# A change to a kernel

A Trainium2 kernel in Tile. Each change is traced through the code before it is run; then its result is given, and at the end why.

## The inputs

From the reference program:

~~~python
D_MODEL = 2048
BATCH = 1
SEQ = 512
DEPTH = 1
CTX_LEN = 256
GRID_W = 64
D_MIX = D_MODEL
GLA_HEADS = 4
GLA_WIDTH = D_MIX // 2
GLA_DV = GLA_WIDTH // GLA_HEADS
GLA_DK = GLA_DV // 2
GLA_QK = GLA_HEADS * GLA_DK
GATE_RANK = 16
GATE_NORMALIZER = 16.0
CHUNK = 64
FOURIER_WIDTH = D_MIX - GLA_WIDTH
FOURIER_GROUPS = 8
FOURIER_GROUP_DIM = FOURIER_WIDTH // FOURIER_GROUPS
N_EXPERTS = 16
CAPACITY_FACTOR = 2
D_EXPERT = D_MODEL // 2
EPS = 1e-6
PROJ_WIDTH = 2 * GLA_QK + 2 * GLA_WIDTH + 2 * GATE_RANK + FOURIER_WIDTH
SPLIT_POINTS = (GLA_QK, 2 * GLA_QK, 2 * GLA_QK + GLA_WIDTH, 2 * GLA_QK + 2 * GLA_WIDTH,
                2 * GLA_QK + 2 * GLA_WIDTH + GATE_RANK, 2 * GLA_QK + 2 * GLA_WIDTH + 2 * GATE_RANK)
kernel_name = 'hybrid_gla_fnet_ec_moe_diffusion_block'
_drawn_inputs = setup_inputs
def setup_inputs(seed: int = 0) -> dict:
    key = jax.random.key(seed)
    ks = jax.random.split(key, 24)
    nrm = lambda k, shape, s: jax.random.normal(k, shape, jnp.float32) * s
    D, L = DEPTH, D_MODEL
    return {
        'x': nrm(ks[0], (BATCH, SEQ, D_MODEL), 1.0),
        'c': nrm(ks[1], (BATCH, D_MODEL), 1.0),
        'ctx': nrm(ks[2], (BATCH, CTX_LEN, D_MODEL), 1.0),
        'c_ctx': nrm(ks[3], (D_MODEL,), 1.0),
        'w_ada': nrm(ks[4], (D, D_MODEL, 6 * D_MODEL), D_MODEL ** -0.5),
        'b_ada': nrm(ks[5], (D, 6 * D_MODEL), 0.02),
        'norm1_g': 1.0 + nrm(ks[6], (D, D_MODEL), 0.02),
        'w_in': nrm(ks[7], (D, D_MODEL, PROJ_WIDTH), D_MODEL ** -0.5),
        'w_a2_f': nrm(ks[8], (D, GATE_RANK, GLA_QK), GATE_RANK ** -0.5),
        'b_a2_f': nrm(ks[9], (D, GLA_QK), 0.1),
        'w_a2_b': nrm(ks[10], (D, GATE_RANK, GLA_QK), GATE_RANK ** -0.5),
        'b_a2_b': nrm(ks[11], (D, GLA_QK), 0.1),
        'gla_norm_g': 1.0 + nrm(ks[12], (D, GLA_WIDTH), 0.02),
        'w_out': nrm(ks[13], (D, D_MIX, D_MODEL), D_MIX ** -0.5),
        'norm2_g': 1.0 + nrm(ks[14], (D, D_MODEL), 0.02),
        'w_router': nrm(ks[15], (D, D_MODEL, N_EXPERTS), D_MODEL ** -0.5),
        'w_e_gate': nrm(ks[16], (D, N_EXPERTS, D_MODEL, D_EXPERT), D_MODEL ** -0.5),
        'w_e_up': nrm(ks[17], (D, N_EXPERTS, D_MODEL, D_EXPERT), D_MODEL ** -0.5),
        'w_e_down': nrm(ks[18], (D, N_EXPERTS, D_EXPERT, D_MODEL), D_EXPERT ** -0.5),
        'final_norm_g': 1.0 + nrm(ks[19], (D_MODEL,), 0.02),
    }
def setup_inputs(seed=0):
    import zlib
    import numpy as np
    out = dict(_drawn_inputs(seed))
    spreads = {}
    factors = {'gla_norm_g': 4.304, 'norm2_g': 2.76, 'final_norm_g': 2.906}
    for name, (base, spread) in spreads.items():
        noise = np.random.default_rng([zlib.crc32(name.encode()), seed]).standard_normal(out[name].shape)
        drawn = base * np.exp(spread * noise) if base else spread * noise
        out[name] = __import__('jax').numpy.asarray(drawn.astype(out[name].dtype))
    for name, factor in factors.items():
        out[name] = (out[name] * factor).astype(out[name].dtype)
    return out
~~~

## The kernel

This version passes the check below. Parts that the changes do not touch are left out, as marked.

~~~python
import concourse.bass as bass
import concourse.tile as tile
from concourse import mybir
F32 = mybir.dt.float32
F32R = mybir.dt.float32r
U32 = mybir.dt.uint32
AF = mybir.ActivationFunctionType
OP = mybir.AluOpType
AX = mybir.AxisListType
PSUM = bass.MemoryType.PSUM
D = 2048
L = 512
LC = 256
NK = 16
NH = 4
NE = 16
EPS = 1e-6
C_ID, C_SEL2, C_SEL4, C_SEL16, C_IOTA, C_ONES, C_TOP = 0, 128, 130, 134, 150, 214, 350
C_F8, C_SCAN, C_MF, C_MB, C_FOLD, C_F, C_S8, C_ALL = 342, 350, 1118, 1246, 1374, 1470, 3297, 3881
F_CT, F_ST, F_ROW, F_CC, F_SC, F_K64, F_ALL = 0, 514, 1026, 1283, 1411, 1539, 1827
FW0 = 48
RD = (3.4, 4.6)
AD = (4.0, 2.5)
FD = (2.5, 1.8)
LD = (3.0, 7.0)
YD = (2.0, 3.0, 3.0, 5.0, 2.0, 1.0, 2.0, 2.0, 2.0)
class Background:
    def __init__(self):
        self.now = 0.0
        self.gens = []
    def add(self, g, delay=0.0):
        self.gens.append([self.now + delay, g])
    def step(self, e):
        try:
            e[0] = max(e[0], self.now - 3.0) + next(e[1])
        except StopIteration:
            self.gens.remove(e)
    def tick(self, us):
        self.now += us
        for e in list(self.gens):
            while e in self.gens and e[0] <= self.now:
                self.step(e)
    def has(self, g):
        return any(e[1] is g for e in self.gens)
    def force(self):
        self.step(next(e for e in self.gens if not e[1].gi_running))
    def drain(self, g=None):
        for e in list(self.gens):
            if g is None or e[1] is g:
                while e in self.gens:
                    self.step(e)
class Slots:
    def __init__(self, pool, name, n, shape, bg):
        self.pool, self.shape, self.bg, self.made, self.of = pool, shape, bg, 0, {}
        self.free = [f"{name}{i}" for i in range(n)]
    def get(self):
        while not self.free:
            self.bg.force()
        tag = self.free.pop(0)
        t = self.pool.tile(self.shape, F32, tag=tag, name=f"{tag}_{self.made}")
        self.made += 1
        self.of[id(t)] = (tag, t)
        return t
    def put(self, *ps):
        for p in ps:
            self.free.append(self.of.pop(id(p))[0])
def build(tc, nc, a, out):
    with tc.tile_pool(name="sb", bufs=1) as sb, tc.tile_pool(name="ps", bufs=1, space=PSUM) as pp, \
            tc.manual_schedule():
        body(tc, nc, a, out, sb, pp)
def body(tc, nc, a, out, sb, pp):
    sync, act, dve, pe, pool = nc.sync, nc.scalar, nc.vector, nc.tensor, nc.gpsimd
    bg = Background()
    PG = Slots(sb, "pg", 24, [128, 2048], bg)
    BK = Slots(pp, "bank", 8, [128, 512], bg)
    TP = sb.tile([128, 4, 512], F32, name="tp")
    tpi = [0]
    def tmp():
        tpi[0] = (tpi[0] + 1) % 4
        return TP[:, tpi[0], :]
    cst = sb.tile([128, C_TOP], F32, name="cst")
    ident = cst[:, C_ID:C_ID + 128]
    sel2 = cst[:, C_SEL2:C_SEL2 + 2]
    sel4 = cst[:, C_SEL4:C_SEL4 + 4]
    sel16 = cst[:, C_SEL16:C_SEL16 + 16]
    iota1 = cst[:, C_IOTA:C_IOTA + 64]
    ones = cst[:, C_ONES:C_ONES + 128]
    one1 = cst[:, C_ONES:C_ONES + 1]
    fold8 = cst[:, C_F8:C_F8 + 8]
    vrows = sb.tile([128, 128], F32, name="vrows")
    grows = sb.tile([40, 128], F32, name="grows")
    cols = sb.tile([128, 168], F32, name="cols")
    spad = sb.tile([128, NK, 32], F32, name="spad")
    scol = sb.tile([128, NK], F32, name="scol")
    epst = sb.tile([128, 1], F32, name="epst")
    s1 = sb.tile([128, NK, 2], F32, name="s1")
    h1 = sb.tile([128, NK, 2], F32, name="h1")
    a2 = sb.tile([128, NK], F32, name="a2")
    b2 = sb.tile([128, NK], F32, name="b2")
    gc = sb.tile([128, 2, NK], F32, name="gc")
    wr = sb.tile([128, NK, 16], F32, name="wr")
    h256 = sb.tile([128, NK, 2], F32, name="h256").bitcast(F32R)
    dT = sb.tile([128, 4, 2], F32, name="dt").bitcast(F32R)
    u64t = sb.tile([128, 24], F32, name="u64t")
    gngh = sb.tile([128, 8], F32, name="gngh")
    st = sb.tile([128, 64], F32, name="st")
# ... lines 107 to 109 left out
    def v3(p, k):
        return p.rearrange("p (k n) -> p k n", k=k)
    X = [PG.get() for _ in range(4)]
    XC = [PG.get() for _ in range(2)]
# ... lines 114 to 121 left out
    for i, v in ((0, "norm1_g"), (16, "norm2_g"), (32, "gla_norm_g")):
        act.dma_start(grows[i:min(i + 16, 40), :], a[v][0].rearrange("(r p) -> r p", p=128))
    pool.memset(spad, 0.0)
    pool.memset(epst, EPS)
    class Stream:
        def __init__(self, chunks, folded, depth=2):
            self.chunks, self.folded, self.hd = chunks, folded, depth
            self.rawp = PG.get()
            self.parts, self.nl, self.ns, self.nf = {}, 0, 0, 0
            self.fw, self.ahead = None, False
        def raw(self, j):
            return self.rawp[:, (j % 2) * 1024:(j % 2) * 1024 + 1024]
        def load(self, q=act):
            if self.nl < len(self.chunks) and self.nl < (max(self.ns, self.nf) if self.ns in self.folded else self.ns) + 2:
                q.dma_start(self.raw(self.nl), self.chunks[self.nl])
                self.nl += 1
        def fold(self, j):
            if j in self.folded and self.nf <= j:
                while self.nl <= j:
                    self.load()
                r, f = self.raw(j), self.fw[j % 2]
                dve.tensor_add(f[:, :512], r[:, :512], r[:, 512:])
                pool.tensor_sub(f[:, 512:], r[:, :512], r[:, 512:])
                self.nf = j + 1
        def split(self):
            n = self.ns
            self.load()
            self.fold(n)
            if self.ahead and n + 1 in self.folded:
                self.load()
                self.fold(n + 1)
                self.load()
            src = self.fw[n % 2] if n in self.folded else self.raw(n)
            p = PG.get()
            act.activation(p[:, :1024].bitcast(F32R), src, AF.Copy)
            dve.tensor_sub(p[:, 1024:].bitcast(F32R), src, p[:, :1024])
            self.parts[n] = p
            self.ns += 1
        def take(self, j):
            while self.ns < min(j + self.hd, len(self.chunks)):
                self.split()
            w = self.parts[j].rearrange("p (s k n) -> p s k n", s=2, k=2).bitcast(F32R)
            return w[:, 0], w[:, 1]
        def done(self, j):
            PG.put(self.parts.pop(j))
    W0 = 64
    ws = Stream([a["w_in"][i] for i in range(W0)] + [a["w_out"][i] for i in range(32)],
                set(range(FW0, W0)) | {W0 + 8 * c + j for c in range(4) for j in range(4, 8)})
    ada_list = [(g, v, q) for g in range(8) for v in range(2) for q in range(2)]
    ada_pages = {}
    ada_next = [0]
    def pump_ada(n):
        while ada_next[0] < len(ada_list) and len(ada_pages) < n:
            g, v, q = k = ada_list[ada_next[0]]
            p = PG.get()
            sync.dma_start(p, a["w_ada1"][g, v, q])
            ada_pages[k] = p
            ada_next[0] += 1
# ... lines 180 to 183 left out
    bsh1, bsc1, bg1, bsh2, bsc2, bg2 = (cols[:, 16 * i:16 * i + 16] for i in range(6))
    n1c, n2c, gng = cols[:, 128:144], cols[:, 144:160], cols[:, 160:168]
    def vectors():
        b = BK.get()
        pe.transpose(b[:, :128], vrows, ident)
        dve.tensor_copy(cols[:, :128], b[:, :128])
        pe.transpose(b[:, 128:168], grows, ident[:40, :40])
        dve.tensor_copy(cols[:, 128:168], b[:, 128:168])
        BK.put(b)
        act.activation(spad[:, :, 0], cols[:, 96:112], AF.Silu)
        act.activation(spad[:, :, 1], cols[:, 112:128], AF.Silu)
        dve.tensor_copy(scol, spad[:, :, 0])
# ... lines 196 to 238 left out
    HL, HC = {}, {}
    def hl(k, s):
        return v3(HL[k // 4][s], 4)[:, k % 4, :].bitcast(F32R)
    def hc(k, s):
        return v3(HC[k // 8][s], 8)[:, k % 8, :].bitcast(F32R)
    def ada_products(g, unit=None):
        b = BK.get()
        for v in range(2):
            for q in range(2):
                p = ada_pages.pop((g, v, q))
                for j in range(8):
                    pe.matmul(b[32 * (j % 4):32 * (j % 4) + 32, v * 256:v * 256 + 256], spad[:, 8 * q + j, :],
                              v3(p, 8)[:, j, :], start=v == 0 and q == 0 and j < 4, stop=v == 1 and q == 1 and j >= 4,
                              skip_group_check=True)
                PG.put(p)
                pump_ada(4)
                if unit:
                    next(unit)
        t = tmp()
        act.activation(t, b, AF.Copy)
        return b, t
    def ada_columns(g, b, t):
        for j in range(4):
            pe.matmul(b[:, 2 * j:2 * j + 2], t[:, j * 128:(j + 1) * 128], sel2, start=True, stop=True)
        ks = slice(2 * g, 2 * g + 2)
        bv = b[:, 0:8].rearrange("p (v k c) -> p v k c", v=2, c=2)
        def bc(x):
            return x[:, ks, None].to_broadcast([128, 2, 2])
        dve.tensor_add(h1[:, ks, :], bv[:, 0], bc(bsh1))
        dve.tensor_add(s1[:, ks, :], bv[:, 1], bc(bsc1))
        dve.scalar_tensor_tensor(s1[:, ks, :], s1[:, ks, :], 1.0, bc(n1c), op0=OP.add, op1=OP.mult)
        BK.put(b)
    def make_h(g):
        if g % 2 == 0:
            HL[g // 2] = (PG.get(), PG.get())
        if g % 4 == 0:
            HC[g // 4] = (PG.get(), PG.get())
        for k in (2 * g, 2 * g + 1):
            for cond, xt, f in ((0, v3(XTl[k // 4], 4)[:, k % 4, :], hl), (1, v3(XTc[k // 8], 8)[:, k % 8, :], hc)):
                dve.tensor_scalar(xt, xt, s1[:, k, cond:cond + 1], h1[:, k, cond:cond + 1], op0=OP.mult, op1=OP.add)
                act.activation(f(k, 0), xt, AF.Copy)
                dve.tensor_sub(f(k, 1), xt, f(k, 0).bitcast(F32))
        if g % 2 == 1:
            PG.put(XTl[g // 2])
        if g % 4 == 3:
            PG.put(XTc[g // 4])
    kb = [BK.get() for _ in range(6)]
    def passes(o, w, h, first, last, sgc=False):
        pe.matmul(o, w[0], h[0], start=first, stop=False, skip_group_check=sgc)
        pe.matmul(o, w[0], h[1], start=False, stop=False, skip_group_check=sgc)
        pe.matmul(o, w[1], h[0], start=False, stop=last, skip_group_check=sgc)
    def k_unit(j):
        whi, wlo = ws.take(j)
        for kk in range(2):
            k = 2 * j + kk
            for n in range(NH):
                w = [x[:, kk, n * 128:(n + 1) * 128] for x in (whi, wlo)]
                passes(kb[n], w, (hl(k, 0), hl(k, 1)), k == 0, k == 15)
                passes(kb[4 + n // 2][:, (n % 2) * 256:(n % 2) * 256 + 256], w, (hc(k, 0), hc(k, 1)),
                       k == 0 and n % 2 == 0, k == 15 and n % 2 == 1, True)
                yield
        ws.done(j)
    ada_columns(0, *ada_products(0))
    make_h(0)
    for g in range(1, 8):
        unit = k_unit(g - 1)
        part = ada_products(g, unit)
        next(unit)
        ada_columns(g, *part)
        make_h(g)
# ... lines 309 to 312 left out
    zsv = zs[:, :1280].rearrange("p (k n) -> p k n", n=80)
    sync.dma_start(zr[:, :640], a["w_z"])
    w2p, zT, fold = ZW[0:98, 0:1024], ZW[0:64, 1024:1792], ZW[0:64, 1792:1888]
    pool.memset(w2p, 0.0)
    for r in (0, 32, 64):
# ... lines 318 to 330 left out
    KT = PG.get()
    KCM = PG.get()
# ... lines 333 to 353 left out
    def gate_rows():
        act.activation(w2r, w2p, AF.Copy)
        dve.tensor_sub(w2r[64:98], w2p[64:98], w2r[64:98].bitcast(F32))
        act.activation(w2r[96:97], w2p[96:97], AF.Copy)
        act.activation(zp[96:98], one1[96:98].to_broadcast([2, 768]), AF.Copy)
        yield 2.0
        pe.matmul(zb[0][0:96, :], fold, zT[:, :L], start=True, stop=True)
        pe.matmul(zb[1][0:96, :LC], fold, zT[:, L:], start=True, stop=True)
        for b, c in ((zb[0], slice(0, L)), (zb[1][:, :LC], slice(L, L + LC))):
            act.activation(zp[0:96, c], b[0:96], AF.Copy)
            dve.tensor_sub(zp[32:64, c], b[32:64], zp[32:64, c].bitcast(F32))
        BK.put(zb[1])
        PG.put(ZW)
        b = zb[0]
        for i, (o, n) in enumerate(((0, 128), (128, 128), (256, 1))):
            pe.matmul(b[:n, 8 * i:8 * i + 8], uf[:, o:o + n], fold8[64:80], start=True, stop=True)
        dve.tensor_copy(u64t[:, 0:16], b[:, 0:16])
        dve.tensor_copy(u64t[0:1, 16:24], b[0:1, 16:24])
        BK.put(b)
    PG.put(zr, zs)
    bg.add(gate_rows(), 3.0)
    def ada_rest(i, delay, depth=2):
        acc = PG.get()
        ring = {}
        nl = 0
        for k in range(NK):
            while nl < min(k + depth, NK) and (nl == k or PG.free):
                ring[nl] = PG.get()
                sync.dma_start(ring[nl], a["w_ada2"][i - 2, nl])
                nl += 1
            p = ring.pop(k)
            if k == 0:
                dve.tensor_scalar(acc, p, scol[:, 0:1], None, op0=OP.mult)
            else:
                dve.scalar_tensor_tensor(acc, p, scol[:, k:k + 1], acc, op0=OP.mult, op1=OP.add)
            PG.put(p)
            yield delay
        yield AD[0]
        b = BK.get()
        for j in range(4):
            pe.matmul(b[32 * j:32 * j + 32, :], ones[:, :32], acc[:, j * 512:(j + 1) * 512], start=True, stop=True)
        t = acc[:, :512]
        act.copy(t, b)
        yield AD[1]
        for q in range(4):
            pe.matmul(b[:, 4 * q:4 * q + 4], t[:, q * 128:(q + 1) * 128], sel4, start=True, stop=True)
        o, bias = {2: (gc[:, 0, :], bg1), 3: (b2, bsh2), 4: (a2, bsc2), 5: (gc[:, 1, :], bg2)}[i]
        def qj(x):
            return x.rearrange("p (j q) -> p q j", q=4)
        dve.tensor_add(qj(o), b[:, :NK].rearrange("p (q j) -> p q j", q=4), qj(bias))
        if i == 4:
            dve.scalar_tensor_tensor(a2, a2, 1.0, n2c, op0=OP.add, op1=OP.mult)
        BK.put(b)
        PG.put(acc)
    def broadcast_cols(i, p, scratch=tmp):
        for q in range(4):
            b, t = BK.get(), scratch()
            for j in range(4):
                js = slice(j * 128, j * 128 + 128)
                dve.tensor_scalar(t[:, js], ident, gc[:, i, 4 * q + j:4 * q + j + 1], None, op0=OP.mult)
                pe.matmul(b[:, js], ones, t[:, js], start=True, stop=True)
            act.copy(p[:, q * 512:q * 512 + 512], b)
            BK.put(b)
            yield 1.3
    def rest(*vectors):
        for i, delay in vectors:
            yield from ada_rest(i, delay)
    rest1 = rest((2, RD[0]), (4, RD[0]), (3, RD[0]))
    bg.add(rest1)
    def tokens(j0, tiles, evac, last=False):
        bs = [BK.get() for _ in tiles]
        for j in range(8):
            whi, wlo = ws.take(j0 + j)
            for t, f in enumerate(tiles):
                for kk in range(2):
                    k = 2 * j + kk
                    h = (f(k, 0), f(k, 1))
                    pe.matmul(bs[t], h[0], whi[:, kk, :], start=k == 0, stop=False)
                    pe.matmul(bs[t], h[0], wlo[:, kk, :], start=False, stop=False)
                    pe.matmul(bs[t], h[1], whi[:, kk, :], start=False, stop=k == 15)
                bg.tick(1.3)
                if j == 7:
                    evac(t, bs[t])
            ws.done(j0 + j)
            if last:
                kdone[0] = 2 * j + 2
        BK.put(*bs)
    lat = [lambda k, s, t=t: hl(k, s)[:, t * 128:(t + 1) * 128] for t in range(4)]
    ctxt = [lambda k, s, t=t: hc(k, s)[:, t * 128:(t + 1) * 128] for t in range(2)]
    V = []
    VC = PG.get()
# ... lines 445 to 447 left out
        def ev(t, b, c=c, vp=vp):
            dst = v3(vp, 4)[:, t, :] if t < 4 else v3(VC, 2)[:, t - 4, c * 512:c * 512 + 512]
            (dve.tensor_copy if t % 2 else act.copy)(dst, b)
# ... lines 451 to 453 left out
    QT = PG.get()
# ... lines 455 to 470 left out
    dcb = st[:, 52:60]
    tables = [None]
    def exp_ln():
        if tables[0] != "natural_log_exp_and_others":
            tables[0] = "natural_log_exp_and_others"
            act.preload_act_table_set(tables[0])
    def gla_head(n):
        kT, qT, kcT = v3(KT, 4)[:, n, :], v3(QT, 4)[:, n, :], KCM[:, n * 256:n * 256 + 256]
        LP = [PG.get(), PG.get()]
        for d in range(2):
            Lq, P = LP[d][:, 0:768], LP[d][:, 768:1536]
            w2 = w2r[:, d * 512 + n * 128:d * 512 + n * 128 + 128]
            m, m2 = BK.get(), BK.get()
            pe.matmul(m, w2, zp[:, :L], start=True, stop=True)
            pe.matmul(m2[:, :LC], w2, zp[:, L:], start=True, stop=True)
            exp_ln()
            act.activation(Lq[:, :L], m, AF.Abs)
            act.activation(Lq[:, L:], m2[:, :LC], AF.Abs)
            act.activation(Lq, Lq, AF.Exp, scale=-1.0)
            act.activation(Lq, Lq, AF.Ln, bias=one1)
            dve.scalar_tensor_tensor(Lq[:, :L], m, 0.0, Lq[:, :L], op0=OP.min, op1=OP.subtract)
            dve.scalar_tensor_tensor(Lq[:, L:], m2[:, :LC], 0.0, Lq[:, L:], op0=OP.min, op1=OP.subtract)
            BK.put(m, m2)
            dve.tensor_tensor_scan(P, scan_m, Lq, 0.0, op0=OP.mult, op1=OP.add)
            yield YD[d]
        KE, SP = PG.get(), PG.get()
        KEv = KE[:, :1536].rearrange("p (a n) -> p a n", n=128)
        QX = [KE[:, 1536 + 256 * d:1792 + 256 * d].rearrange("p (c i) -> p c i", c=4) for d in range(2)]
        PX = [LP[d][:, 1280:1536].rearrange("p (c i) -> p c i", c=4) for d in range(2)]
        def pairs(x):
            return x.rearrange("p (c r i) -> p c r i", r=2, i=64)
        for d in range(2):
            Lq, P, Q = LP[d][:, 0:768], LP[d][:, 768:1536], LP[d][:, 1536:2048]
            dcd = dc[:, 8 * d:8 * d + 8]
            exp_ln()
            act.activation(dcd, P[:, 63:512:64], AF.Exp, scale=1.0 / 16)
            P3 = P[:, :L].rearrange("p (c i) -> p c i", c=8)
            totb = P3[:, :, 63:64].to_broadcast([128, 8, 64])
            L3 = Lq[:, :L].rearrange("p (c i) -> p c i", c=8)
            if d == 0:
                dve.tensor_sub(L3, totb, P3)
                dve.tensor_scalar(Lq[:, L:], P[:, L:], -1.0, P[:, 767:768], op0=OP.mult, op1=OP.add)
                act.activation(Q, P[:, :L], AF.Exp, scale=1.0 / 16)
                act.activation(Lq, Lq, AF.Exp, scale=1.0 / 16)
                act.activation(P[:, :L], P[:, :L], AF.Exp, scale=-1.0 / 16)
            else:
                dve.tensor_sub(Lq, P, Lq)
                dve.tensor_sub(Q.rearrange("p (c i) -> p c i", c=8), totb, L3)
                act.activation(Lq, Lq, AF.Exp, scale=1.0 / 16)
                act.activation(P[:, :L], Q, AF.Exp, scale=-1.0 / 16)
                act.activation(Q, Q, AF.Exp, scale=1.0 / 16)
            fs, sn = d, 1 - d
            dcp = dcd.rearrange("p (c r) -> p c r", r=2)
            dve.tensor_mul(dcb[:, 4 * d:4 * d + 4], dcp[:, :, 0], dcp[:, :, 1])
            dve.tensor_mul(Q, Q, qT)
            dve.tensor_mul(Lq[:, L:], Lq[:, L:], kcT)
            dve.tensor_mul(Lq[:, :L], Lq[:, :L], kT)
            dve.tensor_mul(P[:, :L], P[:, :L], kT)
            L4, Q4 = pairs(Lq[:, :L]), pairs(Q)
            act.copy(QX[d], Q4[:, :, sn, :])
            act.copy(PX[d], L4[:, :, fs, :])
            dve.tensor_mul(Q4[:, :, sn, :], Q4[:, :, sn, :], dcp[:, :, fs:fs + 1].to_broadcast([128, 4, 64]))
            dve.tensor_mul(L4[:, :, fs, :], L4[:, :, fs, :], dcp[:, :, sn:sn + 1].to_broadcast([128, 4, 64]))
            yield YD[2 + d]
        SPv = v3(SP, 8)
        ms = [SP[:, 1024 + 512 * d:1536 + 512 * d] for d in range(2)]
        pool.memset(SP[:, 1024:2048], 0.0)
        for d, mk in enumerate((mask_f, mask_b)):
            for b0, b1 in ((4, 6), (0, 4)):
                b = BK.get()
                for k in range(b0, b1):
                    pe.transpose(b[:, (k - b0) * 128:(k - b0) * 128 + 128], LP[d][:, k * 128:(k + 1) * 128], ident)
                act.copy(KEv[:, 6 * d + b0:6 * d + b1, :], v3(b[:, :(b1 - b0) * 128], b1 - b0))
                BK.put(b)
            fs, sn = d, 1 - d
            b = BK.get()
            Q4, K4 = pairs(LP[d][:, 1536:2048]), pairs(LP[d][:, 768:1280])
# ... lines 548 to 565 left out
        O = [BK.get(), BK.get()]
        def ob(k):
            return O[k // 2][:, (k % 2) * 256:(k % 2) * 256 + 256]
        def vt(t):
            return v3(V[n // 2], 4)[:, t, (n % 2) * 256:(n % 2) * 256 + 256]
# ... lines 571 to 591 left out
        for k in range(4):
            act.activation(t[:, :256], ob(k), AF.Square, accum_out=sso[:, k:k + 1])
        act.activation(sso, sso, AF.Ln, scale=1.0 / 256, bias=epst)
        act.activation(sso, sso, AF.Exp, scale=-0.5)
        yield YD[8]
        while len(Gp) <= n // 2:
            yield 2.0
        for k in range(4):
            gv = v3(Gp[n // 2], 4)[:, k, (n % 2) * 256:(n % 2) * 256 + 256]
            dve.scalar_tensor_tensor(gv, ob(k), sso[:, k:k + 1], gv, op0=OP.mult, op1=OP.mult)
        BK.put(*O)
    YG, YF, U, ready = [], [], [], [0]
    def yt(k, s):
        return v3((YG + YF)[k // 4][s], 4)[:, k % 4, :].bitcast(F32R)
    def gla():
        for n in range(NH):
            yield from gla_head(n)
            if n % 2:
                PG.put(V[n // 2])
        PG.put(KT, KCM, W2, QT, VC)
        for m in range(8):
            if m % 4 == 0:
                YG.append((PG.get(), PG.get()))
            b = BK.get()
            for t in range(4):
                pe.transpose(b[:, t * 128:(t + 1) * 128],
                             v3(Gp[m // 4], 4)[:, t, (m % 4) * 128:(m % 4) * 128 + 128], ident)
            y, z = tmp(), tmp()
            act.activation(y, b, AF.Copy, scale=gngh[:, m:m + 1])
            BK.put(b)
            dve.tensor_add(z[:, 0:1], y[:, 0:1], y[:, 256:257])
            dve.tensor_sub(z[:, 256:257], y[:, 256:257], y[:, 0:1])
            dve.tensor_add(z[:, 1:256], y[:, 1:256], y[:, 511:256:-1])
            dve.tensor_sub(z[:, 257:512], y[:, 511:256:-1], y[:, 1:256])
            act.activation(yt(m, 0), z, AF.Copy)
            dve.tensor_sub(yt(m, 1), z, yt(m, 0).bitcast(F32))
            if m % 4 == 3:
                PG.put(Gp[m // 4])
            yield 1.3
    W64, Y64 = [], []
    def fourier():
        FT, VF, wraw = PG.get(), PG.get(), PG.get()
        pool.memset(wraw[0:72, :], 0.0)
        sync.dma_start(FT[:, :F_ALL], a["consts"][:, C_F:C_F + F_ALL])
        sync.dma_start(VF[0:8, 1300:1884], a["consts"][0:8, C_S8:C_S8 + 584])
        for r in (0, 32, 64):
            sync.dma_start(wraw[r:r + 8, :], a["w_out64"])
        CT = FT[:, F_CT:F_CT + 514].rearrange("p (t n) -> p t n", t=2)
        ST = FT[:, F_ST:F_ST + 512].rearrange("p (t n) -> p t n", t=2)
# ... lines 641 to 662 left out
        DY = BK.get()
# ... lines 664 to 708 left out
    rb = sb.tile([128, 16], F32, name="rb")
    rbb = sb.tile([128, 16], F32, name="rbb")
    g1 = []
    def before_out():
        g1.append(PG.get())
        yield from broadcast_cols(0, g1[0])
        dve.tensor_mul(awr[:, :, 0:16], wr, a2[:, :, None].to_broadcast([128, NK, 16]))
# ... lines 716 to 725 left out
    def rest_out():
        bg.drain(rest1)
        yield from logit_row()
        yield from rest((5, RD[1]))
    rest2 = rest_out()
    def after_v():
        yield from gla()
        bg.add(rest2)
        yield from before_out()
        yield from fourier()
    FF = []
    kdone = [0]
    def fold_h():
        FF.append(PG.get())
        ws.fw = [FF[0][:, 1024:2048], FF[0][:, 0:1024]]
        x, y = FF[0][:, 0:512], FF[0][:, 512:1024]
        pool.memset(y[:, 256:257], 0.0)
        for k in range(NK):
            while kdone[0] <= k:
                yield 1.3
            hi, lo = hl(k, 0), hl(k, 1)
            if k % 4 == 0:
                for s in range(2):
                    act.copy(h256[:, k:k + 4, s], v3(HL[k // 4][s], 4)[:, :, 256].bitcast(F32R))
            pool.tensor_add(x[:, 0:512], hi.bitcast(F32), lo.bitcast(F32))
            act.copy(y[:, 0:1], x[:, 0:1])
            dve.tensor_add(y[:, 1:256], x[:, 1:256], x[:, 511:256:-1])
            dve.tensor_sub(y[:, 257:512], x[:, 1:256], x[:, 511:256:-1])
            act.activation(hi, y, AF.Copy)
            dve.tensor_sub(lo, y, hi.bitcast(F32))
            yield 2.2
    hfold = fold_h()
    gen = after_v()
    bg.add(gen)
    for c in range(2):
        def ev(t, b, gp=[]):
            if not t:
                gp.append(PG.get())
            if c == 0:
                act.activation(v3(gp[0], 4)[:, t, :], b, AF.Silu)
            else:
                (dve.tensor_copy if t % 2 else act.copy)(v3(gp[0], 4)[:, t, :], b)
            if t == 3 and c:
                act.activation(gp[0], gp[0], AF.Silu)
            tables[0] = None
            if t == 3:
                Gp.append(gp.pop())
        if c:
            bg.add(hfold)
        tokens(32 + 8 * c, lat, ev, c)
    bg.drain(hfold)
    ws.ahead = True
    bs = [BK.get() for _ in range(4)]
    for k in range(NK):
        whi, wlo = ws.take(FW0 + k)
        for t, f in enumerate(lat):
            h = (f(k, 0), f(k, 1))
# ... lines 783 to 785 left out
            pe.matmul(bs[t], h[1], whi[:, i, :], start=False, stop=k == 15, skip_group_check=True)
            bg.tick(0.65)
        for s, w in ((0, whi), (0, wlo), (1, whi)):
            pe.matmul(bs[2][0:1, :], h256[:, k, s:s + 1], w[:, 0, :], start=False, stop=k == 15 and s == 1,
                      skip_group_check=True)
        bg.tick(0.5)
        ws.done(FW0 + k)
        if k % 4 == 3:
            PG.put(*HL.pop(k // 4))
    U.append(PG.get())
    for t in range(4):
        (dve.tensor_copy if t % 2 else act.copy)(v3(U[0], 4)[:, t, :], bs[t])
    BK.put(*bs)
    ready[0] = 1
    X = [PG.get() for _ in range(4)]
    for i in range(4):
        sync.dma_start(X[i], a["x_slots"][i])
    while len(YG) < 2:
        bg.force()
    wl = []
    for pr in range(8):
        for kg in range(8):
            for nm in ("w_e_gate", "w_e_up"):
                for e in (2 * pr, 2 * pr + 1):
                    wl.append(a[nm][e, kg])
        for c in range(4):
            for f in range(2):
                for e in (2 * pr, 2 * pr + 1):
                    wl.append(a["w_e_down"][e, c, f])
    wp = {}
    wn = [0]
# ... lines 817 to 832 left out
    ssx = st[:, 0:16].rearrange("p (t c) -> p t c", t=4)
    def logits(c, t):
        b = BK.get()
        for j in range(4):
            pe.transpose(b[:, j * 128:(j + 1) * 128], X[t][:, (4 * c + j) * 128:(4 * c + j + 1) * 128], ident)
        if not XT:
            XT.append(PG.get())
            lgb.append(BK.get())
        xtv = v3(XT[0], 4)
        act.copy(xtv[:, :, t * 128:(t + 1) * 128], v3(b, 4))
        BK.put(b)
        yield LD[1]
        for j in range(4):
            pe.matmul(lgb[0][32 * j:32 * j + 32, t * 128:(t + 1) * 128], awr[:, 4 * c + j, :],
                      xtv[:, j, t * 128:(t + 1) * 128], start=c == 0 and t == 0, stop=c == 3 and t == 3, skip_group_check=True)
    for c in range(4):
        bs = [BK.get() for _ in range(4)]
        cs = slice(c * 512, c * 512 + 512)
        order = [(j, t) for j in range(8) for t in range(4)]
        if c == 3:
            order = order[:16] + [(j, t) for t in (0, 2, 1, 3) for j in range(4, 8)]
        for n, (j, t) in enumerate(order):
            if (j, t) == (4, 0):
                bg.drain(gen)
            whi, wlo = ws.take(W0 + 8 * c + j)
            i, ts = t // 2, slice(t * 128, (t + 1) * 128)
            for k, q in ((2 * j, 0), (2 * j + 1, 1)) if j < 4 else ((4 + j, i),):
                h = [yt(k, s)[:, ts] for s in range(2)]
                pe.matmul(bs[t], h[0], whi[:, q, :], start=k == 0, stop=False, skip_group_check=True)
# ... lines 862 to 867 left out
            if t < 3 and j == 7:
                y = Y64[0][0:72, ts if t < 2 else slice(256, 257)].bitcast(F32R)
                pe.matmul(bs[t][0:128 if t < 2 else 1, :], y, W64[0][0:72, cs].bitcast(F32R), start=False, stop=True,
                          skip_group_check=True)
            bg.tick(1.3 if j < 4 else 0.75)
            if j == 7 and t >= 2:
                t0 = t - 2
                ps, qs = tmp(), tmp()
                dve.tensor_mul(ps, bs[t0], g1[0][:, cs])
                dve.tensor_mul(qs, bs[t], g1[0][:, cs])
                for x, f in ((X[t0][:, cs], dve.tensor_sub), (X[t][:, cs], dve.tensor_add)):
                    dve.tensor_add(x, x, ps)
                    f(x, x, qs)
                for r in (t0, t):
                    act.activation(ps if r == t0 else qs, X[r][:, cs], AF.Square, accum_out=ssx[:, r, c:c + 1])
                    bg.add(logits(c, r), LD[0])
            if t == 3:
                ws.done(W0 + 8 * c + j)
            if c == 3 and (j, t) == (3, 3):
                PG.put(*YG[0], *YG[1])
            if (c, j, t) == (2, 7, 3):
                bg.drain(rest2)
            if c >= 2 and t == 3 and not bg.has(rest2):
                ws.hd = 4
                pump(keep=max(0, min(ws.hd - len(ws.parts), len(ws.chunks) - ws.ns)))
        BK.put(*bs)
    PG.put(*YF[0], g1[0], ws.rawp, FF[0], W64[0], Y64[0])
    pump()
    exp_ln()
# ... lines 897 to 908 left out
    act.activation(rst, rst, AF.Ln, scale=1.0 / D, bias=epst)
    act.activation(rst, rst, AF.Exp, scale=-0.5)
    aff = sb.tile([128, 4, 16], F32, name="aff")
    mx = st[:, 48:52]
    def bc4(x):
        return x[:, :, None].to_broadcast([128, 4, 16])
# ... lines 915 to 929 left out
    m8 = sb.tile([16, 8], F32, name="m8")
# ... lines 931 to 949 left out
    slt = sb.tile([128, 4, 16], F32, name="slt")
# ... lines 951 to 954 left out
    gcol = sb.tile([128, 8], F32, name="gcol")
    def one_hot_tiles(pr):
        return [x.rearrange("p (t s) -> p t s", t=4)
                for x in ((ohr0, ohr0) if pr == 0 else (MI[0][:, 0:512], MI[0][:, 512:1024]))]
# ... lines 959 to 971 left out
    def xe(pr, k):
        if pr == 0 and k < 12:
            return TP[:, (o0 + k // 4) % 4, (k % 4) * 128:(k % 4) * 128 + 128]
        return v3(XE[0], 16)[:, k, :]
# ... lines 976 to 1006 left out
    def oht(pr):
        return OT[0][:, 512 * (pr % 2):512 * (pr % 2) + 512].bitcast(F32R)
    def y_parts():
        return [OT[0][:, 1024 + 512 * s:1536 + 512 * s].bitcast(F32R) for s in range(2)]
    def combine(pr, c, cs=slice(0, 512)):
        n = cs.stop - cs.start
        ch = slice(c * 512 + cs.start, c * 512 + cs.stop)
# ... lines 1014 to 1077 left out
        def hid_t(f):
            b = BK.get()
            for j in range(4):
                pe.transpose(b[:, j * 128:(j + 1) * 128], hid[:, (4 * f + j) * 128:(4 * f + j + 1) * 128], ident)
            act.copy(hidt[:, 4 * f:4 * f + 4, :], v3(b, 4))
            BK.put(b)
# ... lines 1084 to 1136 left out
    act.activation(rsf, rsf, AF.Ln, scale=1.0 / D, bias=epst)
    act.activation(rsf, rsf, AF.Exp, scale=-0.5)
    o_t = out[0].rearrange("(t p) d -> p t d", p=128)
    for c in range(4):
        acc = v3(ACC[c], 4)
        cs = slice(c * 512, c * 512 + 512)
# ... lines 1143 to 1196 left out
_INS = ['x', 'c', 'ctx', 'c_ctx', 'b_ada', 'w_a2_f', 'b_a2_f', 'w_a2_b', 'b_a2_b', 'norm1_g',
        'gla_norm_g', 'norm2_g', 'final_norm_g']
def tiles(w, cols, k):
    n = w.shape[1] // cols
    return w.reshape(-1, k, 128, n, cols).transpose(3, 0, 2, 1, 4).reshape(n, -1, 128, k * cols)
def halves(w):
    import numpy as np
    b = np.concatenate([np.zeros_like(w[..., :1]), w[..., :64:-1]], -1)
    return np.stack([w[..., :64], b], -3)
# ... lines 1206 to 1227 left out
def kernel(**inputs):
# ... lines 1229 to 1235 left out
    aps = {n[3:]: nc.dram_tensor(n, v.shape, mybir.dt.from_np(v.dtype), kind="ExternalInput").ap()
           for n, v in arrays.items()}
    out = nc.dram_tensor("out_0", (1, L, D), F32, kind="ExternalOutput").ap()
# ... lines 1239 to 1244 left out
~~~

## The check

Each version is built for the chip and then run in the instruction-level simulator with its race detector on. The run must end, and the outputs must be finite and agree with the reference within bounds. A version can fail by a data race, a semaphore race, a deadlock, NaN or inf, wrong values, a read of memory that it has not written, or a refusal by the build. The simulator fills memory that was never written with NaN and refuses most reads of bytes that still belong to an earlier tile. Tile gives a tile its slot at its first write; tiles of one tag take their slots in the order in which the code first writes them, while other ready work may be reordered; a deadlock over slots is found when the kernel is built.

## Change 1, to the kernel above

~~~diff
--- before.py
+++ after.py
@@ -19,11 +19,11 @@
 C_F8, C_SCAN, C_MF, C_MB, C_FOLD, C_F, C_S8, C_ALL = 342, 350, 1118, 1246, 1374, 1470, 3297, 3881
 F_CT, F_ST, F_ROW, F_CC, F_SC, F_K64, F_ALL = 0, 514, 1026, 1283, 1411, 1539, 1827
 FW0 = 48
-RD = (3.4, 4.6)
+RD = (4.2, 4.6)
 AD = (4.0, 2.5)
 FD = (2.5, 1.8)
-LD = (3.0, 7.0)
-YD = (2.0, 3.0, 3.0, 5.0, 2.0, 1.0, 2.0, 2.0, 2.0)
+LD = (5.0, 7.0)
+YD = (2.6, 2.0, 2.6, 1.3, 2.0, 1.0, 2.0, 2.0, 2.0)
 class Background:
     def __init__(self):
         self.now = 0.0
@@ -74,9 +74,9 @@
     PG = Slots(sb, "pg", 24, [128, 2048], bg)
     BK = Slots(pp, "bank", 8, [128, 512], bg)
     TP = sb.tile([128, 4, 512], F32, name="tp")
-    tpi = [0]
+    tpi, tpn = [0], [4]
     def tmp():
-        tpi[0] = (tpi[0] + 1) % 4
+        tpi[0] = (tpi[0] + 1) % tpn[0]
         return TP[:, tpi[0], :]
     cst = sb.tile([128, C_TOP], F32, name="cst")
     ident = cst[:, C_ID:C_ID + 128]
@@ -133,7 +133,7 @@
             return self.rawp[:, (j % 2) * 1024:(j % 2) * 1024 + 1024]
         def load(self, q=act):
             if self.nl < len(self.chunks) and self.nl < (max(self.ns, self.nf) if self.ns in self.folded else self.ns) + 2:
-                q.dma_start(self.raw(self.nl), self.chunks[self.nl])
+                (sync if self.nl in self.folded else q).dma_start(self.raw(self.nl), self.chunks[self.nl])
                 self.nl += 1
         def fold(self, j):
             if j in self.folded and self.nf <= j:
@@ -147,16 +147,16 @@
             n = self.ns
             self.load()
             self.fold(n)
-            if self.ahead and n + 1 in self.folded:
-                self.load()
-                self.fold(n + 1)
-                self.load()
             src = self.fw[n % 2] if n in self.folded else self.raw(n)
             p = PG.get()
             act.activation(p[:, :1024].bitcast(F32R), src, AF.Copy)
             dve.tensor_sub(p[:, 1024:].bitcast(F32R), src, p[:, :1024])
             self.parts[n] = p
             self.ns += 1
+            if self.ahead or (self.fw and self.ns == FW0):
+                self.load()
+                self.fold(self.ns)
+                self.load()
         def take(self, j):
             while self.ns < min(j + self.hd, len(self.chunks)):
                 self.split()
@@ -296,11 +296,61 @@
                 passes(kb[n], w, (hl(k, 0), hl(k, 1)), k == 0, k == 15)
                 passes(kb[4 + n // 2][:, (n % 2) * 256:(n % 2) * 256 + 256], w, (hc(k, 0), hc(k, 1)),
                        k == 0 and n % 2 == 0, k == 15 and n % 2 == 1, True)
+                bg.tick(1.0)
                 yield
         ws.done(j)
+    def ada_rest(i, delay, depth=2):
+        acc = PG.get()
+        ring = {}
+        nl = 0
+        for k in range(NK):
+            while nl < min(k + depth, NK) and (nl == k or PG.free):
+                ring[nl] = PG.get()
+                sync.dma_start(ring[nl], a["w_ada2"][i - 2, nl])
+                nl += 1
+            p = ring.pop(k)
+            if k == 0:
+                dve.tensor_scalar(acc, p, scol[:, 0:1], None, op0=OP.mult)
+            else:
+                dve.scalar_tensor_tensor(acc, p, scol[:, k:k + 1], acc, op0=OP.mult, op1=OP.add)
+            PG.put(p)
+            yield delay
+        yield AD[0]
+        b = BK.get()
+        for j in range(4):
+            pe.matmul(b[32 * j:32 * j + 32, :], ones[:, :32], acc[:, j * 512:(j + 1) * 512], start=True, stop=True)
+        t = acc[:, :512]
+        act.copy(t, b)
+        yield AD[1]
+        for q in range(4):
+            pe.matmul(b[:, 4 * q:4 * q + 4], t[:, q * 128:(q + 1) * 128], sel4, start=True, stop=True)
+        o, bias = {2: (gc[:, 0, :], bg1), 3: (b2, bsh2), 4: (a2, bsc2), 5: (gc[:, 1, :], bg2)}[i]
+        def qj(x):
+            return x.rearrange("p (j q) -> p q j", q=4)
+        dve.tensor_add(qj(o), b[:, :NK].rearrange("p (q j) -> p q j", q=4), qj(bias))
+        if i == 4:
+            dve.scalar_tensor_tensor(a2, a2, 1.0, n2c, op0=OP.add, op1=OP.mult)
+        BK.put(b)
+        PG.put(acc)
+    def broadcast_cols(i, p, scratch=tmp):
+        for q in range(4):
+            b, t = BK.get(), scratch()
+            for j in range(4):
+                js = slice(j * 128, j * 128 + 128)
+                dve.tensor_scalar(t[:, js], ident, gc[:, i, 4 * q + j:4 * q + j + 1], None, op0=OP.mult)
+                pe.matmul(b[:, js], ones, t[:, js], start=True, stop=True)
+            act.copy(p[:, q * 512:q * 512 + 512], b)
+            BK.put(b)
+            yield 1.3
+    def rest(*vectors):
+        for v in vectors:
+            yield from ada_rest(*v)
+    rest1 = rest((2, RD[0]), (4, RD[0]), (3, RD[0]))
     ada_columns(0, *ada_products(0))
     make_h(0)
     for g in range(1, 8):
+        if g == 6:
+            bg.add(rest1)
         unit = k_unit(g - 1)
         part = ada_products(g, unit)
         next(unit)
@@ -372,54 +422,6 @@
         BK.put(b)
     PG.put(zr, zs)
     bg.add(gate_rows(), 3.0)
-    def ada_rest(i, delay, depth=2):
-        acc = PG.get()
-        ring = {}
-        nl = 0
-        for k in range(NK):
-            while nl < min(k + depth, NK) and (nl == k or PG.free):
-                ring[nl] = PG.get()
-                sync.dma_start(ring[nl], a["w_ada2"][i - 2, nl])
-                nl += 1
-            p = ring.pop(k)
-            if k == 0:
-                dve.tensor_scalar(acc, p, scol[:, 0:1], None, op0=OP.mult)
-            else:
-                dve.scalar_tensor_tensor(acc, p, scol[:, k:k + 1], acc, op0=OP.mult, op1=OP.add)
-            PG.put(p)
-            yield delay
-        yield AD[0]
-        b = BK.get()
-        for j in range(4):
-            pe.matmul(b[32 * j:32 * j + 32, :], ones[:, :32], acc[:, j * 512:(j + 1) * 512], start=True, stop=True)
-        t = acc[:, :512]
-        act.copy(t, b)
-        yield AD[1]
-        for q in range(4):
-            pe.matmul(b[:, 4 * q:4 * q + 4], t[:, q * 128:(q + 1) * 128], sel4, start=True, stop=True)
-        o, bias = {2: (gc[:, 0, :], bg1), 3: (b2, bsh2), 4: (a2, bsc2), 5: (gc[:, 1, :], bg2)}[i]
-        def qj(x):
-            return x.rearrange("p (j q) -> p q j", q=4)
-        dve.tensor_add(qj(o), b[:, :NK].rearrange("p (q j) -> p q j", q=4), qj(bias))
-        if i == 4:
-            dve.scalar_tensor_tensor(a2, a2, 1.0, n2c, op0=OP.add, op1=OP.mult)
-        BK.put(b)
-        PG.put(acc)
-    def broadcast_cols(i, p, scratch=tmp):
-        for q in range(4):
-            b, t = BK.get(), scratch()
-            for j in range(4):
-                js = slice(j * 128, j * 128 + 128)
-                dve.tensor_scalar(t[:, js], ident, gc[:, i, 4 * q + j:4 * q + j + 1], None, op0=OP.mult)
-                pe.matmul(b[:, js], ones, t[:, js], start=True, stop=True)
-            act.copy(p[:, q * 512:q * 512 + 512], b)
-            BK.put(b)
-            yield 1.3
-    def rest(*vectors):
-        for i, delay in vectors:
-            yield from ada_rest(i, delay)
-    rest1 = rest((2, RD[0]), (4, RD[0]), (3, RD[0]))
-    bg.add(rest1)
     def tokens(j0, tiles, evac, last=False):
         bs = [BK.get() for _ in tiles]
         for j in range(8):
@@ -477,10 +479,12 @@
     def gla_head(n):
         kT, qT, kcT = v3(KT, 4)[:, n, :], v3(QT, 4)[:, n, :], KCM[:, n * 256:n * 256 + 256]
         LP = [PG.get(), PG.get()]
-        for d in range(2):
-            Lq, P = LP[d][:, 0:768], LP[d][:, 768:1536]
+        mb = []
+        def logs(d):
+            Lq = LP[d][:, 0:768]
             w2 = w2r[:, d * 512 + n * 128:d * 512 + n * 128 + 128]
             m, m2 = BK.get(), BK.get()
+            mb.append((m, m2))
             pe.matmul(m, w2, zp[:, :L], start=True, stop=True)
             pe.matmul(m2[:, :LC], w2, zp[:, L:], start=True, stop=True)
             exp_ln()
@@ -488,50 +492,73 @@
             act.activation(Lq[:, L:], m2[:, :LC], AF.Abs)
             act.activation(Lq, Lq, AF.Exp, scale=-1.0)
             act.activation(Lq, Lq, AF.Ln, bias=one1)
+        def sums(d):
+            Lq, P = LP[d][:, 0:768], LP[d][:, 768:1536]
+            m, m2 = mb[d]
             dve.scalar_tensor_tensor(Lq[:, :L], m, 0.0, Lq[:, :L], op0=OP.min, op1=OP.subtract)
             dve.scalar_tensor_tensor(Lq[:, L:], m2[:, :LC], 0.0, Lq[:, L:], op0=OP.min, op1=OP.subtract)
             BK.put(m, m2)
             dve.tensor_tensor_scan(P, scan_m, Lq, 0.0, op0=OP.mult, op1=OP.add)
-            yield YD[d]
+        logs(0)
+        yield YD[0]
+        sums(0)
+        logs(1)
+        yield YD[0]
+        sums(1)
+        yield YD[1]
         KE, SP = PG.get(), PG.get()
         KEv = KE[:, :1536].rearrange("p (a n) -> p a n", n=128)
         QX = [KE[:, 1536 + 256 * d:1792 + 256 * d].rearrange("p (c i) -> p c i", c=4) for d in range(2)]
         PX = [LP[d][:, 1280:1536].rearrange("p (c i) -> p c i", c=4) for d in range(2)]
         def pairs(x):
             return x.rearrange("p (c r i) -> p c r i", r=2, i=64)
-        for d in range(2):
+        def decays(d):
             Lq, P, Q = LP[d][:, 0:768], LP[d][:, 768:1536], LP[d][:, 1536:2048]
             dcd = dc[:, 8 * d:8 * d + 8]
-            exp_ln()
-            act.activation(dcd, P[:, 63:512:64], AF.Exp, scale=1.0 / 16)
             P3 = P[:, :L].rearrange("p (c i) -> p c i", c=8)
             totb = P3[:, :, 63:64].to_broadcast([128, 8, 64])
             L3 = Lq[:, :L].rearrange("p (c i) -> p c i", c=8)
+            fs, sn = d, 1 - d
+            dcp = dcd.rearrange("p (c r) -> p c r", r=2)
+            L4, Q4 = pairs(Lq[:, :L]), pairs(Q)
+            exp_ln()
+            act.activation(dcd, P[:, 63:512:64], AF.Exp, scale=1.0 / 16)
             if d == 0:
+                act.activation(Q, P[:, :L], AF.Exp, scale=1.0 / 16)
                 dve.tensor_sub(L3, totb, P3)
                 dve.tensor_scalar(Lq[:, L:], P[:, L:], -1.0, P[:, 767:768], op0=OP.mult, op1=OP.add)
-                act.activation(Q, P[:, :L], AF.Exp, scale=1.0 / 16)
-                act.activation(Lq, Lq, AF.Exp, scale=1.0 / 16)
-                act.activation(P[:, :L], P[:, :L], AF.Exp, scale=-1.0 / 16)
             else:
                 dve.tensor_sub(Lq, P, Lq)
                 dve.tensor_sub(Q.rearrange("p (c i) -> p c i", c=8), totb, L3)
-                act.activation(Lq, Lq, AF.Exp, scale=1.0 / 16)
+            yield
+            exp_ln()
+            act.activation(Lq, Lq, AF.Exp, scale=1.0 / 16)
+            if d == 0:
+                act.activation(P[:, :L], P[:, :L], AF.Exp, scale=-1.0 / 16)
+            else:
                 act.activation(P[:, :L], Q, AF.Exp, scale=-1.0 / 16)
                 act.activation(Q, Q, AF.Exp, scale=1.0 / 16)
-            fs, sn = d, 1 - d
-            dcp = dcd.rearrange("p (c r) -> p c r", r=2)
+            yield
             dve.tensor_mul(dcb[:, 4 * d:4 * d + 4], dcp[:, :, 0], dcp[:, :, 1])
             dve.tensor_mul(Q, Q, qT)
             dve.tensor_mul(Lq[:, L:], Lq[:, L:], kcT)
             dve.tensor_mul(Lq[:, :L], Lq[:, :L], kT)
             dve.tensor_mul(P[:, :L], P[:, :L], kT)
-            L4, Q4 = pairs(Lq[:, :L]), pairs(Q)
+            yield
             act.copy(QX[d], Q4[:, :, sn, :])
             act.copy(PX[d], L4[:, :, fs, :])
+            yield
             dve.tensor_mul(Q4[:, :, sn, :], Q4[:, :, sn, :], dcp[:, :, fs:fs + 1].to_broadcast([128, 4, 64]))
             dve.tensor_mul(L4[:, :, fs, :], L4[:, :, fs, :], dcp[:, :, sn:sn + 1].to_broadcast([128, 4, 64]))
-            yield YD[2 + d]
+            yield
+        d0, d1 = decays(0), decays(1)
+        for i in range(6):
+            if i < 5:
+                next(d0)
+            if i:
+                next(d1)
+            yield YD[2]
+        yield YD[3]
         SPv = v3(SP, 8)
         ms = [SP[:, 1024 + 512 * d:1536 + 512 * d] for d in range(2)]
         pool.memset(SP[:, 1024:2048], 0.0)
@@ -616,6 +643,7 @@
             for t in range(4):
                 pe.transpose(b[:, t * 128:(t + 1) * 128],
                              v3(Gp[m // 4], 4)[:, t, (m % 4) * 128:(m % 4) * 128 + 128], ident)
+            assert tpn[0] > 1
             y, z = tmp(), tmp()
             act.activation(y, b, AF.Copy, scale=gngh[:, m:m + 1])
             BK.put(b)
@@ -737,23 +765,31 @@
     kdone = [0]
     def fold_h():
         FF.append(PG.get())
-        ws.fw = [FF[0][:, 1024:2048], FF[0][:, 0:1024]]
-        x, y = FF[0][:, 0:512], FF[0][:, 512:1024]
-        pool.memset(y[:, 256:257], 0.0)
-        for k in range(NK):
-            while kdone[0] <= k:
+        ws.fw, ws.ahead = [FF[0][:, 0:1024], FF[0][:, 1024:2048]], True
+        tpn[0] = 1
+        x, ys = TP[:, 1, :], [TP[:, 2, :], TP[:, 3, :]]
+        for y in ys:
+            pool.memset(y[:, 256:257], 0.0)
+        for k in range(NK + 2):
+            while kdone[0] <= min(k, NK - 1):
                 yield 1.3
-            hi, lo = hl(k, 0), hl(k, 1)
-            if k % 4 == 0:
+            if k >= 2:
+                dve.tensor_sub(hl(k - 2, 1), ys[k % 2], hl(k - 2, 0).bitcast(F32))
+            if 0 < k <= NK:
+                y = ys[(k - 1) % 2]
+                dve.tensor_add(y[:, 1:256], x[:, 1:256], x[:, 511:256:-1])
+                dve.tensor_sub(y[:, 257:512], x[:, 1:256], x[:, 511:256:-1])
+                pool.tensor_copy(y[:, 0:1], x[:, 0:1])
+            if k < NK:
+                pool.tensor_add(x, hl(k, 0).bitcast(F32), hl(k, 1).bitcast(F32))
+            yield 1.2
+            if k < NK and k % 4 == 0:
                 for s in range(2):
                     act.copy(h256[:, k:k + 4, s], v3(HL[k // 4][s], 4)[:, :, 256].bitcast(F32R))
-            pool.tensor_add(x[:, 0:512], hi.bitcast(F32), lo.bitcast(F32))
-            act.copy(y[:, 0:1], x[:, 0:1])
-            dve.tensor_add(y[:, 1:256], x[:, 1:256], x[:, 511:256:-1])
-            dve.tensor_sub(y[:, 257:512], x[:, 1:256], x[:, 511:256:-1])
-            act.activation(hi, y, AF.Copy)
-            dve.tensor_sub(lo, y, hi.bitcast(F32))
-            yield 2.2
+            if 0 < k <= NK:
+                act.activation(hl(k - 1, 0), ys[(k - 1) % 2], AF.Copy)
+            yield 1.1
+        tpn[0] = 4
     hfold = fold_h()
     gen = after_v()
     bg.add(gen)
@@ -774,7 +810,6 @@
             bg.add(hfold)
         tokens(32 + 8 * c, lat, ev, c)
     bg.drain(hfold)
-    ws.ahead = True
     bs = [BK.get() for _ in range(4)]
     for k in range(NK):
         whi, wlo = ws.take(FW0 + k)
@@ -792,6 +827,7 @@
         ws.done(FW0 + k)
         if k % 4 == 3:
             PG.put(*HL.pop(k // 4))
+            ws.hd = 3
     U.append(PG.get())
     for t in range(4):
         (dve.tensor_copy if t % 2 else act.copy)(v3(U[0], 4)[:, t, :], bs[t])
@@ -845,6 +881,7 @@
         for j in range(4):
             pe.matmul(lgb[0][32 * j:32 * j + 32, t * 128:(t + 1) * 128], awr[:, 4 * c + j, :],
                       xtv[:, j, t * 128:(t + 1) * 128], start=c == 0 and t == 0, stop=c == 3 and t == 3, skip_group_check=True)
+    ws.hd = 3
     for c in range(4):
         bs = [BK.get() for _ in range(4)]
         cs = slice(c * 512, c * 512 + 512)
@@ -875,12 +912,13 @@
                 ps, qs = tmp(), tmp()
                 dve.tensor_mul(ps, bs[t0], g1[0][:, cs])
                 dve.tensor_mul(qs, bs[t], g1[0][:, cs])
-                for x, f in ((X[t0][:, cs], dve.tensor_sub), (X[t][:, cs], dve.tensor_add)):
-                    dve.tensor_add(x, x, ps)
+                for x, e, f in ((X[t0][:, cs], dve, dve.tensor_sub),) + (
+                        ((X[t][:, cs], pool, pool.tensor_add),) if c < 3 else ((X[t][:, cs], dve, dve.tensor_add),)):
+                    e.tensor_add(x, x, ps)
                     f(x, x, qs)
                 for r in (t0, t):
                     act.activation(ps if r == t0 else qs, X[r][:, cs], AF.Square, accum_out=ssx[:, r, c:c + 1])
-                    bg.add(logits(c, r), LD[0])
+                    bg.add(logits(c, r), LD[0] if r == t0 else LD[0] + 2.0)
             if t == 3:
                 ws.done(W0 + 8 * c + j)
             if c == 3 and (j, t) == (3, 3):
~~~

### Trace

1. Hunks in order.
- Delays `RD`, `LD`, `YD` change. `tmp()` gets the variable modulus `tpn`.
- `load` sends folded chunks to `sync`. `split` moves its look-ahead behind `ns += 1` (`rawp` halves, `fw`).
- `k_unit` ticks. `ada_rest`, `broadcast_cols`, `rest` move up, and `rest1` starts at g = 6 (PG pages, one bank).
- `gla_head` splits into `logs`/`sums` (two banks held over a yield) and two interleaved `decays`.
- An assert on `tpn` enters `gla`.
- `fold_h` is pipelined on `TP[:,1..3]`, `fw` takes all of `FF`, and `ahead` is set early.
- `ws.hd = 3` appears twice.
- The `X[t]` update moves to GpSimd for c < 3, and `logits` delays change.

2. Stream: is a raw half reloaded before use? Chunk j lives in half j % 2.
- Unfolded: after split n, `ns` = n+1, and loads run to chunk n+2, which overwrites raw(n), just consumed.
- Split 47: `ns` = 48, bound max(48,0)+2 = 50, so 49 replaces 47. `fold(48)` writes `fw[0]`, `nf` = 49, and 50 replaces the folded 48.
- Split 48 reads `fw[0]`, folds 49 into `fw[1]` and loads 51. Split 49 reads `fw[1]`, then folds 50 into `fw[0]`, already read.
- Split 63: `ns` = 64 is unfolded, `nl` = 66, and 66 < 66 fails, so chunks 64 and 65 stay intact.
- Split 67: loads 69 over 67, folds 68, loads 70. Split 71 leaves 72 and 73 in place.
- Split 95: `ns` = 96 is not in `folded` (largest member 95), and `nl < len(self.chunks)` stops the load.

`ws.fw` is set at the first tick of `tokens(40)`, long before `take(46)` splits 47. `fold(48)` is now the first write of `FF`, and it precedes every read. Each `sync` load waits only on reads traced earlier, so no cycle forms.

3. `rest1` at g = 6: does it need a bank while `kb` holds six and `ada_products` one? `BK.get()` comes after 16 × 4.2 + 4 ≈ 71 time units. Units 5, 6 and 7 tick at most 24. It takes no bank there, and `scol` comes from `vectors()` earlier.

Printed pages at g = 6: rawp 1, parts 2, ada 4, HL 6, HC 4, XTl 1, XTc 1 = 19. `acc` and two ring pages give 22. `HL[3]` with one ring page held gives 23, and a prefetch gives 24. The prefetch is conditional on `PG.free`. Pages taken in left-out lines cannot be counted.

4. `fold_h` by hand.
- k = 0: `x` = hi0 + lo0, then `h256[0:4]` is copied.
- k = 1: `ys[0]` is built from `x`, then `x` = h1, then hi0 = `ys[0]`.
- k = 2: lo0 = `ys[0]` − hi0, `ys[1]` is built, `x` = h2, hi1 is written.
- k = 3: lo1 comes from `ys[1]`, and `ys[0]` is rewritten one trip after its last read.
- k = 4: the `h256[4:8]` copy reads `HL[1]`, whose first overwrite (hi4) is at k = 5.
- k = 16 builds `ys[1]` and hi15. k = 17 writes lo15 from `ys[17 % 2]` = `ys[1]`.

Both `ys` have columns 0, 1:256 and 257:512 written each trip, and column 256 is zeroed once. `kdone[0] <= min(k, NK - 1)` keeps every overwrite behind the matmuls of `tokens`, and it ends at 16 > 15. The GpSimd operands are all SBUF. The GpSimd copy reads `x` partition for partition.

5. Can the assert fire, that is, can `gla` reach its transposes while `tpn` = 1? Head 2 cannot finish before `len(Gp) > 1`. `Gp[1]` is appended at j = 7, t = 3 of the second `tokens`, after that call's last tick. The next statement is `bg.drain(hfold)`, which steps only `hfold`, takes no slot and ends with `tpn[0] = 4`. The assert therefore sees 4. `broadcast_cols` and the `ps, qs` pair come later still.

6. Other `tmp()` users while `tpn` = 1. Only `gla_head` runs beside `hfold`. A fresh `tmp()` returns `TP[:,0]`, disjoint from `x` and `ys`. The Square scratch `t[:, :256]` is defined in left-out lines 571 to 591, so whether it crosses a yield or is one of two live scratches is not printed.

7. `logs`/`sums`. `sums(0)` returns `m, m2` before `logs(1)` takes two banks. Peak: 4 (`bs`) + 2 + 1 (`ada_rest`) = 7 of 8. ScalarE's Abs reads and VectorE's later reads of one bank are ordered by Tile's bank tracking. Each VectorE op has one PSUM input.

8. `decays`. It has five yields. `d0` is stepped at i = 0..4 and `d1` at i = 1..5, five each, so no StopIteration occurs and the final muls are traced.
- d = 0: `Q` = exp(P/16), `L3` and `Lq[:, L:]` all read `P` in stage 0, before its in-place Exp in stage 1.
- `PX[d]` (1280:1536) is `P[:, 512:768]`, read in stage 0 and overwritten in stage 3.
- d = 1 keeps its order. `dcd` and `dcb` slices are disjoint per d.
- `exp_ln()` heads both stages that use Exp, which covers a Silu traced between them.

9. Pages with the slower heads (about 33 units against 22), counting one yield each for `YD[4..8]`. At the `FF` get: HL 8, KT/KCM/W2/QT/VC 5, V 2, Gp 1, head at most 4, rawp 1, parts 2, FF 1, at most 24. The `Gp[1]` get can force `gen`. Finishing head 1 frees `V[0]` and that head's pages, and head 2 takes two at once. With head 2 holding its four: 8+5+1+2+4+1+2+1 = 24, which fits. `ws.hd = 3` first follows `PG.put(*HL.pop(0))`, which frees two pages. `rest1` lasts 221 units from an earlier start and overlaps head 0. The count there is tight and partly left out.

10. Output projection. GpSimd reads `ps`, `qs` (in `TP`) and `X[t]`, all SBUF. ScalarE's Square then overwrites `ps` and `qs`, a write after read on one tile that Tile orders.

Does the `start` matmul of `lgb` stay first? For c = 0, `logits` for t = 0, 2, 1, 3 fall at +5, +7, +5.75, +7.75, and their matmuls 7 later. t = 0 leads in time and in list order. The next c rewrites the same `xtv` columns about 33 units later, after those matmuls.

11. No printed line gives a fault. The riskiest new access is `fold_h` borrowing `TP[:,1..3]`. It is closed by `tpn[0] = 1` for new scratches and, for the assert, by `while len(Gp) <= n // 2` together with `bg.drain(hfold)`. Two possible faults remain, neither shown: a stale scratch in the left-out part of `gla_head` (wrong values), and page exhaustion at trace time (refusal). The version is expected to pass.

Verdict before the run: it passes the check (chance of passing: 73 in 100).

### Result

The version read memory that it had not written, or went out of bounds.

~~~text
RuntimeError: Attempt to read data for sbuf tensor pg22_211_4060 (id: 238) accessed memory that's potentially conflicting with
  - pg22_68_1053 (line 60, 
~~~

## Trying a fix

The message says that tile 211 of tag `pg22` was read where bytes still belong to tile 68; it is cut after "line 60,", which belongs to the older tile. The likely reader is the output projection on a `YG[1]` page, and tile 68 likely a page of `HL[3]`, freed at k = 15. `while len(YG) < 2` ends once m = 4 is written, but j = 2 and 3 read m = 4 to 7, while `bg.drain(gen)` waits until j = 4. `force()` adds each yield to the generator's due time, so it can run ahead of `bg.now`; j = 0 and 1 tick only 10.4. The new `YD` and added yields make `gla` late enough. A repair must order each `yt` write before its read. Counting finished m and forcing per j keeps the overlap; draining earlier would lose it.

~~~diff
--- before.py
+++ after.py
@@ -629,4 +629,5 @@
         BK.put(*O)
     YG, YF, U, ready = [], [], [], [0]
+    ygn = [0]
     def yt(k, s):
         return v3((YG + YF)[k // 4][s], 4)[:, k % 4, :].bitcast(F32R)
@@ -654,4 +655,5 @@
             act.activation(yt(m, 0), z, AF.Copy)
             dve.tensor_sub(yt(m, 1), z, yt(m, 0).bitcast(F32))
+            ygn[0] = m + 1
             if m % 4 == 3:
                 PG.put(Gp[m // 4])
@@ -892,4 +894,6 @@
             if (j, t) == (4, 0):
                 bg.drain(gen)
+            while j < 4 and ygn[0] < 2 * j + 2:
+                bg.force()
             whi, wlo = ws.take(W0 + 8 * c + j)
             i, ts = t // 2, slice(t * 128, (t + 1) * 128)
~~~

Before j reads blocks 2j and 2j + 1, `ygn` shows both traced, so no matmul can precede their writes. The forced trips m = 5 to 7 take one bank beside the four of `bs` and no new page; `Gp[1]` is merely returned somewhat earlier. The build completed before, so slot counts look safe. The left-out lines leave the page's identity unproved, and a later wrong value may have been hidden. Chance of passing: 82 in 100.

The patched version passed the check.

The run passes, which confirms the counted wait; it does not settle the page identities, which the first try called likely because left-out lines carry the count. Not run on a chip. The patch cures the fault and keeps the change whole, giving up only ticked overlap where `gla` is late. `before_out` reads `gc` and `a2` with no printed wait on `rest1`; `bg.drain(rest1)` sits in `rest2`. That place could be mended too.

## Why change 1 failed

Tile takes dependencies in the order in which the code is traced, so a read traced before its write cannot wait for it.

Before the change the clock protected these lines: with one yield each for `YD[4..6]` and `YD[8]` and three for `YD[7]`, partly left out, heads cost 26 and `gla` finished near 130, against 132.8 ticked by the main code. With heads of 37.1 that slack is gone. A chip would multiply stale page contents into the output.

The trace in hindsight. Step 9 had the decisive number, "the slower heads (about 33 units against 22)", and spent it only on page counts. Step 10, "Output projection", checked `ps`, `qs`, `X[t]` and `lgb`, but never asked who writes `yt(k, s)` before `h = [yt(k, s)[:, ts] ...]`, nor which writes `while len(YG) < 2` covers. Comparing 42 + 3 × 33.1, about 141, with the 132.8 units of printed ticks would have shown `gen` running late, even with one yield each for `YD[4..8]`.

Step 11's "No printed line gives a fault" is false. Its two possible faults, a stale scratch and page exhaustion, were not reported. The patched version passes with those lines and delays unchanged.

To carry over. When a change lengthens the delays of a background generator that is stepped by a trace-time clock, or shortens the ticks of the main line, list every main-line read of its outputs and check that an explicit wait covers the write itself, not merely the page allocation. Where only ticks cover it, add up both clocks.
